# A change to a kernel

A Trainium2 kernel in raw Bass. Each change is traced through the code before it is run; then its result is given, and at the end why.

## The inputs

From the reference program:

~~~python
D_MODEL = 1024
BATCH = 1
SEQ = 256
DEPTH = 2
N_MIXERS = 3
D_FF = 2816
N_SUB = 3
EPS = 1e-6
A_HEADS = 8
A_DK = D_MODEL // A_HEADS
A_DV = D_MODEL // A_HEADS
A_CHUNK = 64
B_HEADS = 8
B_DH = D_MODEL // (2 * B_HEADS)
B_ROT = B_DH // 4
ROPE_THETA = 500000.0
Q_BLOCK = 128
C_WIDTH = 3
N_A = (DEPTH + 2) // N_MIXERS
N_B = (DEPTH + 1) // N_MIXERS
N_C = DEPTH // N_MIXERS
HEAD_DIM = 64
NSA_HEADS = 8
NSA_KV_GROUPS = 2
NSA_HPG = NSA_HEADS // NSA_KV_GROUPS
NSA_WIDTH = NSA_HEADS * HEAD_DIM
KV_WIDTH = NSA_KV_GROUPS * HEAD_DIM
CMP_BLOCK = 32
CMP_STRIDE = 16
CMP_HIDDEN = 128
SEL_BLOCK = 64
SEL_TOPK = 16
WINDOW = 512
GM_GROUPS = 8
GM_CHUNK = 128
GM_WIDTH = GM_GROUPS * HEAD_DIM
N_BRANCH = 2
ROPE_THETA_2 = 10000.0
NEG = -1e30
FORCE = 1e4
IN_SIZES = [NSA_WIDTH, 6 * KV_WIDTH, 3 * NSA_HEADS, 2 * GM_WIDTH, D_MODEL, D_MODEL]
IN_WIDTH = sum(IN_SIZES)
IN_SPLITS = np.cumsum(IN_SIZES)[:-1].tolist()
_drawn_inputs = setup_inputs
def setup_inputs(seed=0):
    out = dict(first_inputs(seed))
    for name, value in second_inputs(seed + 1).items():
        if name != "x":
            out[name + "_2"] = value
    return out
def setup_inputs(seed=0):
    import zlib
    import numpy as np
    out = dict(_drawn_inputs(seed))
    spreads = {}
    factors = {'a_onorm': 4.339,
     'b_qk_g': 5.111,
     'b_subln': 54.256,
     'cmp_pe_2': 52.242,
     'gm_ln_g_2': 61.268,
     'gm_ln_b_2': 69.567,
     'gm_bs_2': 46.308,
     'cmp_w1_2': 3.975,
     'cmp_w2_2': 3.597,
     'ffn_w_in_2': 3.253,
     'ffn_w_out_2': 3.278}
    for name, (base, spread) in spreads.items():
        noise = np.random.default_rng([zlib.crc32(name.encode()), seed]).standard_normal(out[name].shape)
        drawn = base * np.exp(spread * noise) if base else spread * noise
        out[name] = __import__('jax').numpy.asarray(drawn.astype(out[name].dtype))
    for name, factor in factors.items():
        out[name] = (out[name] * factor).astype(out[name].dtype)
    return out
~~~

## The kernel

This version passes the check below. Parts that the changes do not touch are left out, as marked.

~~~python
import math
from contextlib import ExitStack
import concourse.bass as bass
from concourse import mybir
F32 = mybir.dt.float32
F32R = mybir.dt.float32r
I32 = mybir.dt.int32
ACT = mybir.ActivationFunctionType
ALU = mybir.AluOpType
AX = mybir.AxisListType.X
P = 128
S = 256
NT = S // P
D = 1024
ND = D // P
F = 2816
CF = 256
NF = F // CF
PIECE = 2048
RING = 3
ADA_RING = 2
ARENA = 13312
MODS = 9 * ND
EPS = 1e-6
# ... lines 25 to 49 left out
    def next(self, sem, by=1):
        name = label(sem)
        self.n[name] = self.n.get(name, 0) + by
        per = self.per.get(name, 0) if self.i is not None else 0
        return self.i * per + self.n[name] if per else self.n[name]
    def enter(self, i, per):
        self.i, self.per, self.before = i, {label(s): k for s, k in per}, dict(self.n)
# ... lines 57 to 66 left out
def build(nc, T, out, upto=99):
    with ExitStack() as ctx:
        def sb(name, shape, dt=F32):
            return ctx.enter_context(nc.sbuf_tensor(name, shape, dt))
        def sem(name):
            return ctx.enter_context(nc.semaphore(name))
        PY = ctx.enter_context(nc.psum_tensor("PY", [P, 4, 512], F32))
        GU = ctx.enter_context(nc.psum_tensor("GU", [P, 2, 512], F32))
        TM = ctx.enter_context(nc.psum_tensor("TM", [P, 2, 512], F32))
        PYt = PY[:, :, :].rearrange("p b (d s) -> p (b d) s", d=2)
        raw = sb("raw", [P, RING, PIECE])
        wH = sb("wH", [P, RING, PIECE], F32R)
        wL = sb("wL", [P, RING, PIECE], F32R)
# ... lines 80 to 82 left out
        xn = sb("xn", [P, NT, D])
        xH = sb("xH", [P, ND, S], F32R)
        xL = sb("xL", [P, ND, S], F32R)
# ... lines 86 to 88 left out
        gB = sb("gB", [P, D])
# ... lines 90 to 93 left out
        mod = sb("mod", [P, 4 * MODS])
# ... lines 95 to 100 left out
        ang = sb("ang", [P, 2, NT, 8])
        wrap = sb("wrap", [P, 2, NT, 8])
# ... lines 103 to 112 stand in the diff
        shf = sh[:, :, :, :].rearrange("p a t f -> p (a t f)")
        k_, q_, b_ = (M[:, n * D:(n + 1) * D] for n in range(3))
        E = [M[:, n * D:(n + 1) * D] for n in (3, 4, 5)]
        att = M[:, 6 * D:7 * D].rearrange("p (h s) -> p h s", s=P)
        attX = M[:, 7 * D:7 * D + 512].rearrange("p (h s) -> p h s", s=P)
# ... lines 118 to 166 left out
        GUf = GU[:, :, :].rearrange("p b n -> p (b n)")
        PAf = PY[:, 0:2, :].rearrange("p b n -> p (b n)")
        PBf = PY[:, 2:4, :].rearrange("p b n -> p (b n)")
        TMf = TM[:, :, :].rearrange("p b n -> p (b n)")
        s_const = sem("s_const")
        s_ones = sem("s_ones")
        s_raw = [sem(f"s_raw{i}") for i in range(RING)]
        s_high = sem("s_high")
        s_split = sem("s_split")
        s_eaten = sem("s_eaten")
# ... lines 177 to 183 left out
        s_cs = sem("s_cs")
        s_x = sem("s_x")
# ... lines 186 to 191 stand in the diff
        s_modf1 = sem("s_modf1")
        s_xh = sem("s_xh")
        s_xl = sem("s_xl")
        s_scl = sem("s_scl")
        s_gcol = sem("s_gcol")
        s_gp = sem("s_gp")
        s_gb = sem("s_gb")
# ... lines 199 to 249 left out
        PHASES = [(l, j) for l in range(4) for j in range(3)][:upto]
        PIECES = [20, 16, 26, 26]
# ... lines 252 to 259 left out
        def _(sp):
            t = Tally()
            def load(view, k0, nk, lo, width):
                slot = t.next("piece") % RING
                sp.wait_ge(s_split, t.next(s_split))
                dst = raw[:, slot, 0:nk * width].rearrange("p (k n) -> p k n", k=nk)
                for q in range(2):
                    sp.dma_start(dst[:, q * nk // 2:(q + 1) * nk // 2, :],
                                 view[:, k0 + q * nk // 2:k0 + (q + 1) * nk // 2, lo:lo + width]
                                 ).then_inc(s_raw[slot], 16)
            def load_up(l, j, c, q):
                names, i = LAYERS[l]
                v = T[names["wi"]][i, j // 2].rearrange("(k p) (two f) -> p k two f", p=P, two=2)
                slot = t.next("piece") % RING
                sp.wait_ge(s_split, t.next(s_split))
                dst = raw[:, slot, :].rearrange("p (k two f) -> p k two f", k=4, two=2)
                for g in range(2):
                    sp.dma_start(dst[:, :, g, :], v[:, 4 * q:4 * q + 4, g, bass.ds(c * CF, CF)]
                                 ).then_inc(s_raw[slot], 16)
            def load_down(l, j, c):
                names, i = LAYERS[l]
                v = T[names["wo"]][i, j // 2].rearrange("(c k p) n -> c p k n", p=P, k=2)
                slot = t.next("piece") % RING
                sp.wait_ge(s_split, t.next(s_split))
                dst = raw[:, slot, :].rearrange("p (k n) -> p k n", k=2)
                for k in range(2):
                    sp.dma_start(dst[:, k, :], v[bass.ds(c, 1), :, k, :].rearrange("c p n -> p (c n)")
                                 ).then_inc(s_raw[slot], 16)
            def load_ada(l, c, q):
                names, i = LAYERS[l]
                v = T[names["ada"]][i].rearrange("(k p) n -> p k n", p=P)
                slot = t.next("ada") % ADA_RING
                sp.wait_ge(s_adafree, t.next(s_adafree))
                sp.dma_start(ada[:, slot, :].rearrange("p (k n) -> p k n", k=4),
                             v[:, 4 * q:4 * q + 4, bass.ds(c * 512, 512)]).then_inc(s_ada[slot], 16)
            def ffn(l, j):
                load_up(l, j, 0, 0)
                load_up(l, j, 0, 1)
                la, c0, turns = ada_turns(l, j)
                def loop(first, count, with_ada):
                    with sp.Fori(0, count) as i:
                        t.enter(i, [(s_split, 3), ("piece", 3), (s_adafree, 2 * with_ada), ("ada", 2 * with_ada)])
                        load_up(l, j, first + i, 0)
                        if with_ada:
                            load_ada(la, c0 + i, 0)
                        load_up(l, j, first + i, 1)
                        if with_ada:
                            load_ada(la, c0 + i, 1)
                        load_down(l, j, first + i - 1)
# ... lines 309 to 315 stand in the diff
                load_down(l, j, NF - 1)
            sp.dma_start(rows[0:16, 0, :], T["vec_rows"][0:16, :]).then_inc(s_const, 16)
            sp.dma_start(cst[:, :], T["table"]).then_inc(s_const, 16)
            sp.dma_start(rows[16:P, 0, :], T["vec_rows"][16:P, :]).then_inc(s_const, 16)
            sp.dma_start(rows[0:64, 5, :], T["cmp_pe_2"].rearrange("l j (k two) d -> (l j k) (two d)", two=2)
# ... lines 321 to 330 left out
            sp.dma_start(x[:, :, :], T["x"][0].rearrange("(t p) d -> p t d", p=P)).then_inc(s_const, 16)
# ... lines 332 to 334 left out
            for l, j in PHASES:
# ... lines 336 to 346 left out
                elif l == 1:
                    for name, halves in (("b_w_in", 6), ("b_w_out", 2)):
                        w = T[name][0].rearrange("(k p) n -> p k n", p=P)
                        for h in range(halves):
                            load(w, 0, 4, h * 512, 512)
# ... lines 352 to 358 stand in the diff
                                         T["cmp_w1_2"][i, k].rearrange("(l two) d f -> two d l f", two=2)[two]
                                         ).then_inc(s_w1, 16)
                    sp.dma_start(w2_[:, :, :], T["cmp_w2_2"][i].rearrange("j f d -> f j d")).then_inc(s_w1, 16)
                    sp.dma_start(ws_, T["gm_ws_2"][i].rearrange("g t s -> t g s")).then_inc(s_gm, 16)
                    for k, name in enumerate(("gm_ln_g_2", "gm_ln_b_2")):
                        sp.dma_start(ln_[:, k, :], T[name][i].unsqueeze(0).broadcast_to([P, 512])).then_inc(s_gm, 16)
# ... lines 365 to 371 left out
                    w = T["w_out_2"][i].rearrange("(k p) n -> p k n", p=P)
                    for h in range(2):
# ... lines 374 to 383 stand in the diff
        def _(act):
            t = Tally(done=RING)
            def cut(words=PIECE):
                slot = t.next("piece") % RING
# ... lines 388 to 416 stand in the diff
            def hidden_high():
                act.wait_ge(s_ht, t.next(s_ht))
                act.activation(hH[:, :, :].rearrange("p f s -> p (f s)"), TM[:, 0, :], ACT.Copy).then_inc(s_hh, 1)
            def ffn(l, j):
                norm(l, j)
                silu_gate()
                def loop(count):
# ... lines 424 to 431 stand in the diff
                    t.leave(count)
                _, _, turns = ada_turns(l, j)
                if turns:
                    loop(turns)
# ... lines 436 to 442 stand in the diff
                act.activation(dst, src, ACT.Square).then_inc(s_sq, 1)
            def head_root(n):
                act.wait_ge(s_hvar, t.next(s_hvar))
                act.activation(st8[:, 1, 0:n], st8[:, 0, 0:n], ACT.Sqrt).then_inc(s_hsd, 1)
            def evacuate(dst, src, func=ACT.Copy):
                act.wait_ge(s_eaten, t.next("done", 2))
                act.activation(dst, src, func).then_inc(s_readA, 1)
            def chained(instruction):
                instruction.then_inc(s_act, 1)
                act.wait_ge(s_act, t.next(s_act))
            def high_out(dst, src):
                act.wait_ge(s_ot, t.next(s_ot))
# ... lines 455 to 461 stand in the diff
                    act.activation(k_, GUf, ACT.Sigmoid, scale=-1.0)
                    act.activation(E[0], GUf, ACT.Abs).then_inc(s_key, 1)
                    if grp == 0:
                        cut()
                    act.wait_ge(s_eaten, t.next("done", 2))
# ... lines 467 to 471 left out
                    act.activation(E[0], E[0], ACT.Ln, bias=1.0).then_inc(s_ln, 1)
# ... lines 473 to 494 left out
            def high_bank(b):
                act.wait_ge(s_ot, t.next(s_ot))
                act.activation(xH2[:, b, :], PY[:, b, :], ACT.Copy).then_inc(s_xh, 1)
            def exponentials(u, width):
                act.wait_ge(s_max, t.next(s_max))
                for m in range(4):
                    ins = act.activation(p_[u % 2][:, m, 0:width], p_[u % 2][:, m, 0:width], ACT.Exp,
                                         bias=stu[:, u % 2, m:m + 1], accum_out=stu[:, u % 2, 4 + m:5 + m])
                ins.then_inc(s_exp, 1)
            def weights_out(u, width):
# ... lines 505 to 517 stand in the diff
                    act.activation(sq_, banks, ACT.Square).then_inc(s_sq, 1)
                    head_root(16)
# ... lines 520 to 523 left out
                    act.activation(dst, TMf, ACT.Copy).then_inc(s_aT, 1)
# ... lines 525 to 542 left out
                t.next("done", 4)
            def turned(dst, src):
                act.wait_ge(s_ot, t.next(s_ot))
# ... lines 546 to 552 stand in the diff
                act.wait_ge(s_ot, t.next(s_ot))
                src = TMf.rearrange("p (m s) -> p m s", s=S)
                dst = cT_.rearrange("p j g s -> p (j g) s")
                act.activation(dst[0:64], src[0:64], ACT.Copy)
                act.activation(dst[64:P, :, 0:S - 1], src[64:P, :, 1:S], ACT.Copy).then_inc(s_aT, 1)
                cut()
                cut()
                act.wait_ge(s_eaten, t.next("done", 6))
# ... lines 561 to 573 left out
                act.activation(mv_[:, :, 1], mv_[:, :, 1], ACT.Sqrt).then_inc(s_bns, 1)
# ... lines 575 to 597 left out
                for u in range(8):
# ... lines 599 to 602 left out
                    if tile:
                        act.activation(aT2[u % 2], TMf, ACT.Copy).then_inc(s_aT, 1)
                    else:
                        act.activation(aT2[u % 2][:, 0:512], TM[:, u % 2, :], ACT.Copy).then_inc(s_aT, 1)
                    if u == 4:
                        act.wait_ge(s_o, t.next(s_o))
                        act.activation(yo_[:, 0, :], GU[:, 0, :], ACT.Copy).then_inc(s_readA, 1)
                act.wait_ge(s_o, t.next(s_o))
                act.activation(yo_[:, 1, :], GU[:, 1, :], ACT.Copy).then_inc(s_readA, 1)
# ... lines 612 to 619 left out
                cut()
# ... lines 621 to 629 stand in the diff
                    hgrn()
                elif l == 1:
# ... lines 632 to 642 stand in the diff
            def chained(instruction):
                instruction.then_inc(s_dve, 1)
                dve.wait_ge(s_dve, t.next(s_dve))
            def cut(words=PIECE):
                slot = t.next("piece") % RING
                dve.wait_ge(s_high, t.next(s_high))
                dve.tensor_tensor(wL[:, slot, 0:words], raw[:, slot, 0:words], wH[:, slot, 0:words],
                                  ALU.subtract).then_inc(s_split, 1)
            def ada_products(l, q):
                slot = t.next("ada") % ADA_RING
                dve.wait_ge(s_ada[slot], t.next(s_ada[slot], 16))
# ... lines 654 to 664 left out
            def ada_store(l, c):
# ... lines 666 to 677 stand in the diff
                gate = mod[:, m + 2 * ND:m + 3 * ND]
                if l < 2:
                    chained(dve.tensor_scalar(gcol[:, :], gate, 1.0, factor, ALU.add, ALU.mult))
                else:
                    chained(dve.tensor_scalar(gcol[:, :], gate, factor, None, ALU.mult))
                dve.tensor_copy(shf.rearrange("p (d n) -> p d n", n=P),
                                bc(gcol[:, :].unsqueeze(2), [P, ND, P])).then_inc(s_gcol, 1)
# ... lines 685 to 704 stand in the diff
            def hidden_low():
# ... lines 706 to 723 stand in the diff
                    with dve.Fori(0, count) as i:
                        per = [("piece", 3), (s_high, 3), (s_silu, 1), (s_hh, 1)]
                        if with_ada:
                            per += [("ada", 2), (s_dve, 9), (s_modp, 1)] + [(s, 16) for s in s_ada]
                        t.enter(i, per)
# ... lines 729 to 738 stand in the diff
                            ada_store(la, c0 + i)
                    t.leave(count)
                if turns:
                    loop(turns, 1)
# ... lines 743 to 749 stand in the diff
                dve.tensor_scalar(st8[:, 0, 0:groups], st8[:, 2, 0:groups], 1.0 / width, EPS,
                                  ALU.mult, ALU.add).then_inc(s_hvar, 1)
                dve.wait_ge(s_hsd, t.next(s_hsd))
                chained(dve.reciprocal(st8[:, 3, 0:groups], st8[:, 1, 0:groups]))
                chained(dve.tensor_tensor(spread, src, bc(st8[:, 3, 0:groups].unsqueeze(2), [P, groups, width]),
                                          ALU.mult))
            def low_out(dst, src, high):
                dve.wait_ge(s_xh, t.next(s_xh))
                dve.tensor_tensor(dst, src, high, ALU.subtract).then_inc(s_xl, 1)
            def exponents(n, e):
                if n < 8:
# ... lines 761 to 768 left out
                    dve.tensor_tensor(e4[:, :, 0, :], ref, b4[:, :, 0, :], ALU.subtract).then_inc(s_expo, 1)
# ... lines 770 to 775 left out
                dve.tensor_tensor(e4[:, :, 3, :], e4[:, :, 3, :], bc(b4[:, :, 2, 63:64], [P, 4, 64]),
                                  ALU.add).then_inc(s_expo, 1)
# ... lines 778 to 783 left out
            def select(n):
# ... lines 785 to 792 left out
                    ins = dve.tensor_copy(attX, src[:, 0:4, :])
# ... lines 794 to 801 stand in the diff
                    dve.tensor_scalar(b_, GUf, 0.0, None, ALU.min).then_inc(s_readD, 1)
# ... lines 803 to 839 left out
            def low_bank(b):
                dve.wait_ge(s_xh, t.next(s_xh))
                dve.tensor_tensor(xL2[:, b, :], PY[:, b, :], xH2[:, b, :], ALU.subtract).then_inc(s_xl, 1)
# ... lines 843 to 867 left out
            def mask_and_max(u, tile, banks):
                dve.wait_ge(s_score, t.next(s_score))
                src, dst, width = banks.rearrange("p (m s) -> p m s", s=S), p_[u % 2], P * (tile + 1)
                if tile:
                    dve.tensor_scalar(dst[:, :, 0:P], src[:, :, 0:P], 0.125, None, ALU.mult)
                dve.scalar_tensor_tensor(dst[:, :, tile * P:width], src[:, :, tile * P:width], 0.125,
                                         bc(causal.unsqueeze(1), [P, 4, P]), ALU.mult, ALU.add).then_inc(s_scored, 1)
# ... lines 875 to 877 left out
            def difference(u, tile):
                width, stt = P * (tile + 1), stu[:, u % 2, :]
# ... lines 880 to 893 left out
            def rotate(x1, x2, cos, sin, y1, y2, tmp):
# ... lines 895 to 898 left out
                dve.tensor_tensor(y1, tmp[0], tmp[1], ALU.subtract)
# ... lines 900 to 907 stand in the diff
                shape = [P, NT, 8, 8]
                for c in range(4):
                    banks = GUf if c % 2 == 0 else PAf
# ... lines 911 to 948 left out
            def gated(u, tile):
                width, stt = P * (tile + 1), stu[:, u % 2, :]
# ... lines 951 to 958 left out
                for m in range(4):
                    ins = dve.tensor_scalar(a2_[u % 2][:, m, 0:width], p_[u % 2][:, m, 0:width],
# ... lines 961 to 968 stand in the diff
                    dve.tensor_copy(cd_[:, i], bc(GU[:, i, 0:256].rearrange("p (m n) -> p m n", n=64).unsqueeze(2),
                                                  [P, 4, 2, 64]))
                dve.tensor_copy(v2_[:, 0], GU[:, :, 384:512])
                keys_rotated(GU[:, :, 256:384], 0).then_inc(s_on, 1)
# ... lines 973 to 976 left out
                dve.wait_ge(s_eaten, t.next("done", 2))
# ... lines 978 to 993 left out
                keys_rotated(GU[:, :, 0:128], 1).then_inc(s_on, 1)
# ... lines 995 to 1015 left out
                dve.tensor_scalar(mv_[:, :, 1], mv_[:, :, 1], EPS, None, ALU.add).then_inc(s_bnv, 1)
# ... lines 1017 to 1025 left out
                dve.tensor_tensor(vg_, vg_, bc(ln_[:, 1:2, :], [P, NT, 512]), ALU.add).then_inc(s_vn, 1)
# ... lines 1027 to 1060 left out
                dve.tensor_tensor(pcf, pcf, spread(0), ALU.subtract).then_inc(s_cx, 1)
# ... lines 1062 to 1083 left out
                for h in range(2):
                    cols_h = slice(h * 512, (h + 1) * 512)
                    dve.wait_ge(s_eaten, t.next("done", 14 if h == 0 else 2))
                    dve.tensor_tensor(xn[:, :, cols_h], GU[:, :, :], sg_[0][:, :, cols_h], ALU.mult)
                    chained(dve.tensor_tensor(y_, PY[:, 0:2, :], sg_[1][:, :, cols_h], ALU.mult))
                    dve.tensor_tensor(xn[:, :, cols_h], xn[:, :, cols_h], y_, ALU.add).then_inc(s_merged, 1)
# ... lines 1090 to 1104 left out
            dve.memset(ones[:, :], 1.0).then_inc(s_ones, 1)
            dve.sem_inc(s_split, RING)
            dve.sem_inc(s_adafree, ADA_RING)
            dve.wait_ge(s_cs, 1)
            chained(dve.tensor_copy(cols[:, :], TM[:, 0, 0:P]))
            chained(dve.tensor_copy(peT[:, :], TM[:, 0, P:P + 64]))
            dve.wait_ge(s_col, 2)
            chained(dve.tensor_copy(bT[:, :], TM[:, 1, 0:4 * MODS]))
            for c in range(ADA_FIRST):
# ... lines 1114 to 1122 stand in the diff
                    hgrn()
                elif l == 1:
# ... lines 1125 to 1143 stand in the diff
            def times_three(outs, aH, aL, wh, wl, first, last):
                n = len(outs)
                for i in range(n):
                    pe.matmul(outs[i], aH, wh[i], start=first, stop=False)
                for i in range(n):
                    pe.matmul(outs[i], aH, wl[i], start=False, stop=False)
                for i in range(n):
                    ins = pe.matmul(outs[i], aL, wh[i], start=False, stop=last)
                return ins
            def gate_broadcast():
                pe.wait_ge(s_gcol, t.next(s_gcol))
                for d in range(ND):
# ... lines 1156 to 1181 stand in the diff
                        ins = pe.transpose(TM[:, 0, f * S + i * P:f * S + (i + 1) * P],
                                           sh[:, 1, i, f * P:(f + 1) * P], ident)
                ins.then_inc(s_ht, 1)
            def down(first, last):
                slot = t.next("piece") % RING
                pe.wait_ge(s_split, t.next(s_split))
                pe.wait_ge(s_hl, t.next(s_hl))
                for i in range(NT):
                    for f in range(2):
                        a = slice(i * P, (i + 1) * P)
                        halves = [slice(f * D + h * 512, f * D + (h + 1) * 512) for h in range(2)]
# ... lines 1193 to 1198 stand in the diff
                for k in range(4):
# ... lines 1200 to 1209 stand in the diff
                    turn_hidden()
                    up(1)
                    if with_ada:
# ... lines 1213 to 1223 left out
                rest = NF - 1 - max(turns, 1)
                if rest:
                    loop(rest, False)
# ... lines 1227 to 1250 stand in the diff
                        o = banks[:, n * S:(n + 1) * S]
                        pe.matmul(o, wH[:, slot, w], xH[:, d, :], start=(d == 0 and n % 2 == 0), stop=False,
                                  skip_group_check=True)
                        pe.matmul(o, wH[:, slot, w], xL[:, d, :], start=False, stop=False, skip_group_check=True)
# ... lines 1255 to 1268 stand in the diff
                    pe.wait_ge(s_readD, t.next(s_readD))
                    by_token(banks, 0)
                    by_token(banks, 1)
# ... lines 1272 to 1314 left out
                pe.wait_ge(s_xl, t.next(s_xl, 2))
# ... lines 1316 to 1318 left out
            def scores(u, tile, keys, heads, queries=qT):
                banks = (PBf if u % 2 == 0 else PAf).rearrange("p (m s) -> p m s", s=S)
# ... lines 1321 to 1328 left out
            def turn_weights(u, tile, maps):
                pe.wait_ge(s_a, t.next(s_a))
                for h in range(2):
                    for k in range(tile + 1):
                        n = h * (tile + 1) + k
# ... lines 1334 to 1347 stand in the diff
                pe.wait_ge(s_aT, t.next(s_aT))
                keys = lambda h: kT[:, h, :]
# ... lines 1350 to 1375 left out
                pe.wait_ge(s_xl, t.next(s_xl, 4))
# ... lines 1377 to 1390 left out
            def turn_tiles(dst, src):
                for d in range(4):
                    for i in range(NT):
# ... lines 1394 to 1406 stand in the diff
                pe.wait_ge(s_readD, t.next(s_readD))
                chunk(A, width=280)
# ... lines 1409 to 1475 left out
                pe.wait_ge(s_xl, t.next(s_xl))
# ... lines 1477 to 1516 left out
                pe.wait_ge(s_xl, t.next(s_xl))
# ... lines 1518 to 1528 left out
                pe.wait_ge(s_xl, t.next(s_xl, 4))
# ... lines 1530 to 1532 left out
            pe.sem_inc(s_eaten, RING)
# ... lines 1534 to 1536 left out
            pe.transpose(TM[:, 0, P:P + 64], rows[0:64, 5, :], ident[0:64, 0:64]).then_inc(s_col, 1)
# ... lines 1538 to 1597 left out
~~~

## The check

Each version is built for the chip and then run in the instruction-level simulator with its race detector on. The run must end, and the outputs must be finite and agree with the reference within bounds. A version can fail by a data race, a semaphore race, a deadlock, NaN or inf, wrong values, a read of memory that it has not written, or a refusal by the build. The simulator fills memory that was never written with NaN and refuses most reads of bytes that still belong to an earlier tile.

## Change 1, to the kernel above

~~~diff
--- before.py
+++ after.py
@@ -103,10 +103,13 @@
         lam = sb("lam", [P, 8])
         ones = sb("ones", [P, 1])
         st = sb("st", [P, 8])
+        rstd = sb("rstd", [P, NT])
         scl = sb("scl", [P, ND])
         gcol = sb("gcol", [P, ND])
         M = sb("M", [P, ARENA])
-        modf = M[:, 0:2 * D].rearrange("p (b n) -> p b n", b=4)
+        modf = M[:, 0:2 * D].rearrange("p (t d s) -> p t d s", t=NT, d=ND)
+        diag = M[:, 2 * D:2 * D + NT * P].rearrange("p (t s) -> p t s", t=NT)
+        PT = PY[:, :, :].rearrange("p (t b) (d s) -> p t (b d) s", t=NT, s=P)
         xH2 = xH[:, :, :].rearrange("p (b d) s -> p b (d s)", d=2)
         xL2 = xL[:, :, :].rearrange("p (b d) s -> p b (d s)", d=2)
         ident = cst[:, C_ID:C_ID + P]
@@ -186,6 +189,7 @@
         s_ss = sem("s_ss")
         s_var = sem("s_var")
         s_sd = sem("s_sd")
+        s_y = sem("s_y")
         s_xn = sem("s_xn")
         s_xt = sem("s_xt")
         s_modf0 = sem("s_modf0")
@@ -309,7 +313,7 @@
                     t.leave(count)
                 if turns:
                     if l == 2 and j == 2:
-                        sp.wait_ge(s_x, 3 * l + 2)
+                        sp.wait_ge(s_x, NT * (3 * l + 2))
                     loop(1, turns, 1)
                 if turns < NF - 1:
                     loop(1 + turns, NF - 1 - turns, 0)
@@ -352,7 +356,7 @@
                             load(w, 4, 4, h * 512, 512)
                 else:
                     i = l - 2
-                    sp.wait_ge(s_x, 3 * l - 1)
+                    sp.wait_ge(s_x, NT * (3 * l - 1))
                     for k in range(2):
                         for two in range(2):
                             sp.dma_start(w1_[k].rearrange("p (l f) -> p l f", f=P)[two * 64:(two + 1) * 64],
@@ -374,10 +378,10 @@
                         load(w, 0, 4, h * 512, 512)
                         load(w, 4, 4, h * 512, 512)
             if len(PHASES) == 12:
-                sp.wait_ge(s_x, 11)
+                sp.wait_ge(s_x, NT * 11)
                 sp.dma_start(ln_, T["final_g_2"].unsqueeze(0).broadcast_to([P, D])
                              .rearrange("p (a n) -> p a n", a=2)).then_inc(s_const, 16)
-            sp.wait_ge(s_x, len(PHASES) + (len(PHASES) == 12))
+            sp.wait_ge(s_x, NT * (len(PHASES) + (len(PHASES) == 12)))
             sp.dma_start(out[0].rearrange("(t p) d -> p t d", p=P), x[:, :, :]).then_inc(s_out, 16)
             sp.wait_ge(s_out, 16)
         @block.scalar
@@ -388,29 +392,42 @@
                 act.wait_ge(s_raw[slot], t.next(s_raw[slot], 32))
                 act.wait_ge(s_eaten, t.next(s_eaten))
                 act.activation(wH[:, slot, 0:words], raw[:, slot, 0:words], ACT.Copy).then_inc(s_high, 1)
-            def squares_and_roots(first=False):
+            def root_table():
+                act.activation(st[:, 7:8], ones[:, :], ACT.Sqrt)
+            def root(i, first=False):
                 if not first:
                     act.wait_ge(s_x, t.next(s_x))
+                act.activation(xn[:, i, :], x[:, i, :], ACT.Square, accum_out=st[:, i:i + 1]).then_inc(s_ss, 1)
+                act.wait_ge(s_var, t.next(s_var))
+                act.activation(st[:, 4 + i:5 + i], st[:, 2 + i:3 + i], ACT.Sqrt).then_inc(s_sd, 1)
+            def norm(l, j):
+                m = (3 * l + j) * 3 * ND
+                root_table()
+                act.wait_ge(s_scl, t.next(s_scl))
                 for i in range(NT):
-                    act.activation(xn[:, i, :], x[:, i, :], ACT.Square, accum_out=st[:, i:i + 1]).then_inc(s_ss, 1)
-                act.wait_ge(s_var, t.next(s_var))
-                act.activation(st[:, 4:6], st[:, 2:4], ACT.Sqrt).then_inc(s_sd, 1)
-            def norm(l, j):
-                squares_and_roots((l, j) == PHASES[0])
+                    root(i, (l, j) == PHASES[0])
+                    toks = slice(i * P, (i + 1) * P)
+                    def high(b):
+                        act.activation(xH[:, 2 * b:2 * b + 2, toks], modf[:, i, 2 * b:2 * b + 2, :],
+                                       ACT.Copy).then_inc(s_xh, 1)
+                    def modulate(b):
+                        for d in (2 * b, 2 * b + 1):
+                            ins = act.activation(modf[:, i, d, :], PT[:, i, d, :], ACT.Identity,
+                                                 bias=mod[:, m + d:m + d + 1], scale=scl[:, d:d + 1])
+                        ins.then_inc(s_modf1, 1)
+                    act.wait_ge(s_modf0, t.next(s_modf0))
+                    high(0)
+                    act.wait_ge(s_xt, t.next(s_xt, 2))
+                    modulate(2)
+                    act.wait_ge(s_modf0, t.next(s_modf0))
+                    high(1)
+                    modulate(3)
+                    act.wait_ge(s_modf1, t.next(s_modf1, 1))
+                    high(2)
+                    act.wait_ge(s_modf1, t.next(s_modf1, 1))
+                    high(3)
                 act.wait_ge(s_gp, t.next(s_gp))
-                act.activation(gB[:, :], TM[:, :, :].rearrange("p b n -> p (b n)"), ACT.Copy).then_inc(s_gb, 1)
-                act.wait_ge(s_scl, t.next(s_scl))
-                m = (3 * l + j) * 3 * ND
-                for b in (1, 3):
-                    act.wait_ge(s_xt, t.next(s_xt, 2))
-                    for d in (2 * b, 2 * b + 1):
-                        ins = act.activation(modf[:, b, (d % 2) * S:(d % 2 + 1) * S], PYt[:, d, :], ACT.Identity,
-                                             bias=mod[:, m + d:m + d + 1], scale=scl[:, d:d + 1])
-                    ins.then_inc(s_modf1, 1)
-                    act.wait_ge(s_modf0, t.next(s_modf0))
-                    act.activation(xH2[:, b - 1, :], modf[:, b - 1, :], ACT.Copy).then_inc(s_xh, 1)
-                    act.wait_ge(s_modf1, t.next(s_modf1))
-                    act.activation(xH2[:, b, :], modf[:, b, :], ACT.Copy).then_inc(s_xh, 1)
+                act.activation(gB[:, :], TMf, ACT.Copy).then_inc(s_gb, 1)
             def silu_gate():
                 act.wait_ge(s_eaten, t.next("done", 2))
                 act.activation(sh[:, 0, :, :], GU[:, :, 0:CF], ACT.Silu).then_inc(s_silu, 1)
@@ -424,8 +441,8 @@
                     with act.Fori(0, count) as i:
                         t.enter(i, [("piece", 3), (s_eaten, 3), ("done", 3), (s_ht, 1)] + [(s, 32) for s in s_raw])
                         cut()
+                        hidden_high()
                         cut()
-                        hidden_high()
                         cut()
                         silu_gate()
                         t.next("done")
@@ -436,7 +453,6 @@
                 if turns < NF - 1:
                     loop(NF - 1 - turns)
                 hidden_high()
-                cut()
                 t.next("done")
             def head_norm(src, dst):
                 act.wait_ge(s_o, t.next(s_o))
@@ -455,7 +471,6 @@
                 act.activation(dst, src, ACT.Copy).then_inc(s_xh, 1)
             def hgrn():
                 norm(0, 1)
-                cut()
                 cut()
                 for grp in range(2):
                     act.wait_ge(s_eaten, t.next("done", 2))
@@ -505,13 +520,12 @@
                 act.wait_ge(s_at, t.next(s_at))
                 act.activation(aT[u % 2][:, 0:width], TM[:, u % 2, 0:width], ACT.Copy).then_inc(s_aT, 1)
             def diff():
+                norm(1, 1)
+                cut()
                 act.wait_ge(s_trig, 1)
                 act.activation(lam[:, 2:4], lam[:, 0:2], ACT.Exp)
                 act.activation(ang[:, :, :, :].rearrange("p a t n -> p (a t n)"),
                                ang[:, :, :, :].rearrange("p a t n -> p (a t n)"), ACT.Sin).then_inc(s_trigd, 1)
-                norm(1, 1)
-                cut()
-                cut()
                 for c in range(4):
                     banks = GUf if c % 2 == 0 else PAf
                     act.wait_ge(s_eaten, t.next("done", 2))
@@ -546,7 +560,6 @@
                 act.activation(dst, src, ACT.Copy).then_inc(s_aT, 1)
             def nsa(l):
                 norm(l, 1)
-                cut()
                 cut()
                 cut(4 * 280)
                 cut(4 * 280)
@@ -621,9 +634,9 @@
                 t.next("done", 8)
             act.wait_ge(s_col, 1)
             act.activation(cs[:, :], TM[:, 0, 0:2 * ND], ACT.Silu).then_inc(s_cs, 1)
-            cut()
-            cut()
             for n, (l, j) in enumerate(PHASES):
+                for _ in range(3):
+                    cut()
                 if j != 1:
                     ffn(l, j)
                 elif l == 0:
@@ -632,11 +645,9 @@
                     diff()
                 else:
                     nsa(l)
-                if n + 1 < len(PHASES):
-                    cut()
-                    cut()
             if len(PHASES) == 12:
-                squares_and_roots()
+                for i in range(NT):
+                    root(i)
         @block.vector
         def _(dve):
             t = Tally(done=RING)
@@ -666,12 +677,13 @@
                 dve.wait_ge(s_modp, t.next(s_modp))
                 at = l * MODS + 4 * c
                 chained(dve.tensor_tensor(mod[:, bass.ds(at, 4)], TM[:, 1, 0:4], bT[:, bass.ds(at, 4)], ALU.add))
-            def tile_roots():
-                dve.wait_ge(s_ss, t.next(s_ss, NT))
-                dve.tensor_scalar(st[:, 2:4], st[:, 0:2], 1.0 / D, EPS, ALU.mult, ALU.add).then_inc(s_var, 1)
+            def root(i):
+                dve.wait_ge(s_ss, t.next(s_ss))
+                dve.tensor_scalar(st[:, 2 + i:3 + i], st[:, i:i + 1], 1.0 / D, EPS, ALU.mult, ALU.add
+                                  ).then_inc(s_var, 1)
                 dve.wait_ge(s_sd, t.next(s_sd))
-                chained(dve.reciprocal(st[:, 6:8], st[:, 4:6]))
-            def norm(l, j):
+                chained(dve.reciprocal(rstd[:, i:i + 1], st[:, 4 + i:5 + i]))
+            def columns(l, j):
                 m = (3 * l + j) * 3 * ND
                 g = 2 * ND + (3 * l + j) * ND
                 factor = 0.5 if j != 1 else 1.0
@@ -685,20 +697,40 @@
                 dve.scalar_tensor_tensor(scl[:, :], mod[:, m + ND:m + 2 * ND], 1.0, cols[:, g:g + ND],
                                          ALU.add, ALU.mult).then_inc(s_scl, 1)
                 dve.wait_ge(s_scl, t.next(s_scl))
-                tile_roots()
+            def gated_output(i):
+                chained(dve.tensor_tensor(xn[:, i, :], PY[:, 2 * i:2 * i + 2, :].rearrange("p b n -> p (b n)"),
+                                          gB[:, :], ALU.mult))
+            def add_output(i):
+                dve.tensor_tensor(x[:, i, :], x[:, i, :], xn[:, i, :], ALU.add).then_inc(s_x, 1)
+            def boundary(l, j, pieces):
+                m = (3 * l + j) * 3 * ND
+                columns(l, j)
+                if pieces:
+                    dve.wait_ge(s_gb, t.next(s_gb))
+                    dve.wait_ge(s_y, t.next(s_y))
+                    gated_output(0)
+                    add_output(0)
                 for i in range(NT):
-                    dve.tensor_scalar(xn[:, i, :], x[:, i, :], st[:, 6 + i:7 + i], None,
-                                      ALU.mult).then_inc(s_xn, 1)
-                for b in (0, 2):
-                    dve.wait_ge(s_xt, t.next(s_xt, 1 + b // 2))
-                    for d in (2 * b, 2 * b + 1):
-                        ins = dve.tensor_scalar(modf[:, b, (d % 2) * S:(d % 2 + 1) * S], PYt[:, d, :],
-                                                scl[:, d:d + 1], mod[:, m + d:m + d + 1], ALU.mult, ALU.add)
-                    ins.then_inc(s_modf0, 1)
-                t.next(s_xt)
-                for b in range(4):
-                    dve.wait_ge(s_xh, t.next(s_xh))
-                    dve.tensor_tensor(xL2[:, b, :], modf[:, b, :], xH2[:, b, :], ALU.subtract).then_inc(s_xl, 1)
+                    toks = slice(i * P, (i + 1) * P)
+                    root(i)
+                    dve.tensor_scalar(diag[:, i, :], ident, rstd[:, i:i + 1], None, ALU.mult).then_inc(s_xn, 1)
+                    if pieces and i == 0:
+                        dve.wait_ge(s_eaten, t.next("done", pieces))
+                        gated_output(1)
+                    dve.wait_ge(s_xt, t.next(s_xt))
+                    for b in range(2):
+                        for d in (2 * b, 2 * b + 1):
+                            ins = dve.tensor_scalar(modf[:, i, d, :], PT[:, i, d, :], scl[:, d:d + 1],
+                                                    mod[:, m + d:m + d + 1], ALU.mult, ALU.add)
+                        ins.then_inc(s_modf0, 1)
+                    t.next(s_xt)
+                    for b in range(4):
+                        dve.wait_ge(s_xh, t.next(s_xh))
+                        dve.tensor_tensor(xL[:, 2 * b:2 * b + 2, toks], modf[:, i, 2 * b:2 * b + 2, :],
+                                          xH[:, 2 * b:2 * b + 2, toks], ALU.subtract).then_inc(s_xl, 1)
+                        if pieces and i == 0 and b == 1:
+                            add_output(1)
+                cut()
             def hidden():
                 dve.wait_ge(s_silu, t.next(s_silu))
                 dve.tensor_tensor(sh[:, 1, :, :], sh[:, 0, :, :], GU[:, :, CF:2 * CF], ALU.mult).then_inc(s_h, 1)
@@ -706,18 +738,7 @@
                 dve.wait_ge(s_hh, t.next(s_hh))
                 dve.tensor_tensor(hL[:, :, :].rearrange("p f s -> p (f s)"), TM[:, 0, :],
                                   hH[:, :, :].rearrange("p f s -> p (f s)"), ALU.subtract).then_inc(s_hl, 1)
-            def residual(pieces):
-                dve.wait_ge(s_gb, t.next(s_gb))
-                dve.wait_ge(s_eaten, t.next("done", pieces))
-                for i in range(NT):
-                    ins = dve.tensor_tensor(xn[:, i, :], PY[:, 2 * i:2 * i + 2, :].rearrange("p b n -> p (b n)"),
-                                            gB[:, :], ALU.mult)
-                    if i == NT - 1:
-                        chained(ins)
-                dve.tensor_tensor(x[:, :, :], x[:, :, :], xn[:, :, :], ALU.add).then_inc(s_x, 1)
-                dve.wait_ge(s_x, t.next(s_x))
             def ffn(l, j):
-                norm(l, j)
                 hidden()
                 la, c0, turns = ada_turns(l, j)
                 def loop(count, with_ada):
@@ -729,10 +750,9 @@
                         cut()
                         if with_ada:
                             ada_products(la, 0)
-                        cut()
-                        if with_ada:
                             ada_products(la, 1)
                         hidden_low()
+                        cut()
                         cut()
                         hidden()
                         if with_ada:
@@ -743,7 +763,6 @@
                 if turns < NF - 1:
                     loop(NF - 1 - turns, 0)
                 hidden_low()
-                cut()
             def head_norm(src, groups, width, spread, sq):
                 dve.wait_ge(s_sq, t.next(s_sq))
                 chained(dve.tensor_reduce(st8[:, 2, 0:groups], sq, AX, ALU.add))
@@ -794,8 +813,6 @@
                 ins.then_inc(s_sel, 1)
                 dve.wait_ge(s_sel, t.next(s_sel))
             def hgrn():
-                norm(0, 1)
-                cut()
                 cut()
                 for grp in range(2):
                     dve.wait_ge(s_key, t.next(s_key))
@@ -900,8 +917,6 @@
                 return dve.tensor_tensor(y2, tmp[2], tmp[3], ALU.add)
             def diff():
                 lambda_and_angles()
-                norm(1, 1)
-                cut()
                 cut()
                 q16 = qk_.rearrange("p (g n) -> p g n", n=64)
                 q4 = qk_.rearrange("p (t g n) -> p t g n", t=NT, n=64)
@@ -961,8 +976,6 @@
                                             stt[:, 12 + m:13 + m], None, ALU.mult)
                 ins.then_inc(s_a, 1)
             def nsa(l):
-                norm(l, 1)
-                cut()
                 cut()
                 dve.wait_ge(s_eaten, t.next("done", 2))
                 for i in range(NT):
@@ -1114,9 +1127,11 @@
                 ada_products(0, 0)
                 ada_products(0, 1)
                 ada_store(0, c)
-            cut()
-            cut()
+            pieces = 0
             for n, (l, j) in enumerate(PHASES):
+                cut()
+                cut()
+                boundary(l, j, pieces)
                 if j != 1:
                     ffn(l, j)
                 elif l == 0:
@@ -1125,19 +1140,21 @@
                     diff()
                 else:
                     nsa(l)
-                if n + 1 < len(PHASES):
-                    cut()
-                    cut()
-                residual(3 * NF if j != 1 else PIECES[l] - (22 if l > 1 else 0))
+                pieces = 3 * NF if j != 1 else PIECES[l] - (22 if l > 1 else 0)
+            dve.wait_ge(s_gb, t.next(s_gb))
+            dve.wait_ge(s_y, t.next(s_y))
+            gated_output(0)
+            add_output(0)
+            dve.wait_ge(s_eaten, t.next("done", pieces))
+            gated_output(1)
+            add_output(1)
             if len(PHASES) == 12:
-                tile_roots()
                 dve.wait_ge(s_const, 16 * (N_CONST + 1))
                 fg = ln_.rearrange("p a n -> p (a n)")
                 for i in range(NT):
-                    ins = dve.scalar_tensor_tensor(x[:, i, :], x[:, i, :], st[:, 6 + i:7 + i], fg, ALU.mult, ALU.mult)
-                    if i == 0:
-                        chained(ins)
-                ins.then_inc(s_x, 1)
+                    root(i)
+                    dve.scalar_tensor_tensor(x[:, i, :], x[:, i, :], rstd[:, i:i + 1], fg, ALU.mult, ALU.mult
+                                             ).then_inc(s_x, 1)
         @block.tensor
         def _(pe):
             t = Tally(s_split=RING)
@@ -1156,26 +1173,32 @@
                     ins = pe.matmul(TM[:, d // 4, (d % 4) * P:(d % 4 + 1) * P], shf[:, d * P:(d + 1) * P], ident,
                                     start=True, stop=True)
                 ins.then_inc(s_gp, 1)
-            def norm(l, j):
+            def turn_x(i):
+                pe.wait_ge(s_xn, t.next(s_xn))
+                for d in range(ND):
+                    ins = pe.matmul(PT[:, i, d, :], x[:, i, d * P:(d + 1) * P], diag[:, i, :], start=True, stop=True)
+                    if d % 4 == 3:
+                        ins.then_inc(s_xt, 1)
+            def norm_and_first():
                 gate_broadcast()
-                pe.wait_ge(s_xn, t.next(s_xn, NT))
-                for d in range(ND):
-                    for i in range(NT):
-                        ins = pe.transpose(PYt[:, d, i * P:(i + 1) * P], xn[:, i, d * P:(d + 1) * P], ident)
-                    if d % 2:
-                        ins.then_inc(s_xt, 1)
-            def up(q, fresh=False):
-                slot = t.next("piece") % RING
-                pe.wait_ge(s_split, t.next(s_split))
+                turn_x(0)
+                slots = [t.next("piece") % RING for _ in range(2)]
+                pe.wait_ge(s_split, t.next(s_split, 2))
                 for i in range(NT):
-                    for k in range(4):
-                        if fresh and i == 0 and k % 2 == 0:
+                    toks = slice(i * P, (i + 1) * P)
+                    for d in range(ND):
+                        if d % 2 == 0:
                             pe.wait_ge(s_xl, t.next(s_xl))
-                        d = 4 * q + k
-                        a, b = slice(i * P, (i + 1) * P), slice(k * 512, (k + 1) * 512)
-                        ins = times_three([GU[:, i, :]], xH[:, d, a], xL[:, d, a], [wH[:, slot, b]], [wL[:, slot, b]],
-                                          d == 0, d == ND - 1)
-                ins.then_inc(s_eaten, 1)
+                        slot, b = slots[d // 4], slice(d % 4 * 512, (d % 4 + 1) * 512)
+                        ins = times_three([GU[:, i, :]], xH[:, d, toks], xL[:, d, toks], [wH[:, slot, b]],
+                                          [wL[:, slot, b]], d == 0, d == ND - 1)
+                        if i == 1 and d % 4 == 3:
+                            ins.then_inc(s_eaten, 1)
+                        if i == 0 and d == 5:
+                            turn_x(1)
+                pe.wait_ge(s_gb, t.next(s_gb))
+            def up(q):
+                by_token([GU[:, i, :] for i in range(NT)], q)
             def turn_hidden():
                 for i in range(NT):
                     for f in range(2):
@@ -1193,6 +1216,8 @@
                         ins = times_three([PY[:, 2 * i + h, :] for h in range(2)], hH[:, f, a], hL[:, f, a],
                                           [wH[:, slot, b] for b in halves], [wL[:, slot, b] for b in halves],
                                           first and f == 0, last and f == 1)
+                    if last and i == 0:
+                        ins.then_inc(s_y, 1)
                 ins.then_inc(s_eaten, 1)
             def ada_sums():
                 pe.wait_ge(s_acc, t.next(s_acc))
@@ -1200,10 +1225,7 @@
                     ins = pe.matmul(TM[:, 1, k:k + 1], acc[:, k * P:(k + 1) * P], ones[:, :], start=True, stop=True)
                 ins.then_inc(s_modp, 1)
             def ffn(l, j):
-                norm(l, j)
-                up(0, True)
-                up(1, True)
-                pe.wait_ge(s_gb, t.next(s_gb))
+                norm_and_first()
                 def turn(with_ada, first=False):
                     pe.wait_ge(s_h, t.next(s_h))
                     up(0)
@@ -1227,24 +1249,22 @@
                 pe.wait_ge(s_h, t.next(s_h))
                 turn_hidden()
                 down(False, True)
-            def by_token(banks, q, fresh=False, width=512, tiles=(0, ND - 1)):
+            def by_token(banks, q, width=512, tiles=(0, ND - 1), end=False):
                 slot = t.next("piece") % RING
                 pe.wait_ge(s_split, t.next(s_split))
                 for i in range(NT):
                     for k in range(4):
-                        if fresh and i == 0 and k % 2 == 0:
-                            pe.wait_ge(s_xl, t.next(s_xl))
                         d = 4 * q + k
                         a, b = slice(i * P, (i + 1) * P), slice(k * width, (k + 1) * width)
                         ins = times_three([banks[i]], xH[:, d, a], xL[:, d, a], [wH[:, slot, b]], [wL[:, slot, b]],
                                           d == tiles[0], d == tiles[1])
+                    if end and i == 0:
+                        ins.then_inc(s_y, 1)
                 ins.then_inc(s_eaten, 1)
-            def by_channel(banks, q, fresh=False):
+            def by_channel(banks, q):
                 slot = t.next("piece") % RING
                 pe.wait_ge(s_split, t.next(s_split))
                 for k in range(4):
-                    if fresh and k % 2 == 0:
-                        pe.wait_ge(s_xl, t.next(s_xl))
                     d = 4 * q + k
                     for n in range(4):
                         w = slice(k * 512 + n * P, k * 512 + (n + 1) * P)
@@ -1255,14 +1275,17 @@
                         ins = pe.matmul(o, wL[:, slot, w], xH[:, d, :], start=False, stop=(d == ND - 1),
                                         skip_group_check=True)
                 ins.then_inc(s_eaten, 1)
-            def project(q, h, fresh=False):
-                by_token([PY[:, 2 * i + h, :] for i in range(NT)], q, fresh)
+            def project(q, h):
+                by_token([PY[:, 2 * i + h, :] for i in range(NT)], q, end=(q == 1 and h == 1))
             def hgrn():
-                norm(0, 1)
+                gate_broadcast()
+                turn_x(0)
+                turn_x(1)
+                pe.wait_ge(s_xl, t.next(s_xl, 8))
                 pe.wait_ge(s_gb, t.next(s_gb))
                 A, B = [GU[:, i, :] for i in range(NT)], [PY[:, i, :] for i in range(NT)]
-                by_channel(GUf, 0, True)
-                by_channel(GUf, 1, True)
+                by_channel(GUf, 0)
+                by_channel(GUf, 1)
                 by_channel(PAf, 0)
                 by_channel(PAf, 1)
                 for banks in (A, B):
@@ -1334,14 +1357,13 @@
                         ins = pe.transpose(TM[:, u % 2, n * P:(n + 1) * P], a_[u % 2][:, h, k * P:(k + 1) * P], ident)
                 ins.then_inc(s_at, 1)
             def diff():
-                norm(1, 1)
-                pe.wait_ge(s_gb, t.next(s_gb))
+                norm_and_first()
                 A, B = [GU[:, i, :] for i in range(NT)], [PY[:, i, :] for i in range(NT)]
-                for c in range(6):
+                for c in range(1, 6):
                     if c > 1:
                         pe.wait_ge(s_readD, t.next(s_readD))
                     for q in range(2):
-                        by_token(B if c % 2 else A, q, c == 0)
+                        by_token(B if c % 2 else A, q)
                     if c:
                         turn_chunk(c - 1)
                 pe.wait_ge(s_readA, t.next(s_readA, 2))
@@ -1394,13 +1416,11 @@
                         ins = pe.transpose(dst[:, d * S + i * P:d * S + (i + 1) * P], src(i, d), ident)
                 ins.then_inc(s_ot, 1)
             def nsa(l):
-                norm(l, 1)
+                norm_and_first()
                 A, B = [GU[:, i, :] for i in range(NT)], [PY[:, i, :] for i in range(NT)]
-                def chunk(banks, fresh=False, width=512):
+                def chunk(banks, width=512):
                     for q in range(2):
-                        by_token([b[:, 0:width] for b in banks], q, fresh, width)
-                chunk(A, True)
-                pe.wait_ge(s_gb, t.next(s_gb))
+                        by_token([b[:, 0:width] for b in banks], q, width)
                 chunk(B)
                 pe.wait_ge(s_on, t.next(s_on))
                 turn_tiles(TMf, lambda i, m: cd_[:, i, m].rearrange("p c n -> p (c n)"))
~~~

### Trace

**Step 1. The hunks, in order.**
- Buffers: new `rstd`; `modf` reshaped to (t d s) on `M[:, 0:2D]`; new `diag` on `M[:, 2D:2D+256]`; `PT` views PY, with tile t on banks 2t and 2t+1.
- `s_y` is added.
- SP: every `s_x` threshold is multiplied by NT.
- ACT `norm` goes per tile. `root_table` reads `ones`. The `gB` copy moves to the end.
- ACT cuts: three before each phase instead of two. One is removed from each mixer and from the end of `ffn`. `hidden_high` moves up inside the loop. In `diff`, the Exp and Sin move after `norm`.
- DVE: `residual` and `norm` become `columns` and `boundary`. Two cuts come before `boundary` and one at its end. The loop is reordered, and the last residual follows the phase loop.
- PE: transposes become matmuls of `x` by `diag`. `norm_and_first` interleaves the first chunk, and `s_y` is raised after tile 0 of the last piece.

**Step 2. Is the new transpose right?** `pe.matmul(PT[:, i, d, :], x[:, i, d*P:...], diag[:, i, :])` gives x.T @ diag(rstd), which is [channel, token] already scaled. Operands are in SBUF and the output is 128 fp32 columns inside one bank. `x[:, i]` was written by `add_output(i)`. ACT waits for that `s_x` before raising `s_ss`, and DVE raises `s_xn` only after `s_ss`. The read is ordered.

**Step 3. PSUM sharing.** DVE takes d 0..3 (bank 2i) after the first `s_xt`, and ACT takes d 4..7 (bank 2i+1) after the second. `gated_output(0)` reads banks 0 and 1 after `s_y`, while PE finishes tile 1 in banks 2 and 3. `turn_x(1)` needs `s_xn` 2, which follows the chained `gated_output(1)`. The Trainium skill's PSUM page makes different banks safe together, so these pairs do not collide.

**Step 4. Counts.** Per phase, `s_xl` and `s_xh` rise by 8. `norm_and_first` waits 2 × 4 times, and `hgrn` waits `t.next(s_xl, 8)`. `s_x` rises 2 × 12 in the phases plus 2 at the end, making 26 = `NT * 13`. `s_gb` is raised 12 times and waited on by DVE 11 + 1 times. FFN cuts on ACT are 3 + 30 = 33 = 3·NF; on DVE they are 2 + 1 + 30. All agree.

**Step 5. Is `gB` overwritten early?** ACT copies it after all of tile 1's `high` calls. Those need `s_modf0` of tile 1, which DVE raises after `gated_output(1)`. Closed by that chain. TM is protected on PE by `pe.wait_ge(s_gb, ...)` at the end of `norm_and_first`.

**Step 6. Who orders `ones` for ACT?** `root_table` reads it before any `s_scl` wait. DVE's memset raises `s_ones`, for which no printed ACT line waits. ACT does wait for `s_col` from PE, but the lines just before that transpose are left out. A PE wait for `s_ones` there would order it; this stays open.

**Step 7. Do `diag` and the later loads into the arena overlap?** The offsets of `w1_`, `ws_` and `ln_` are left out, so nothing can be concluded.

**Step 8. The ordinary FFN's third cut.** SP loads up(0,0), up(0,1), and then in its loop up(1,0), up(1,1), down(0). ACT's third cut before the phase is therefore up(1,0), the first load of SP's loop. Its `s_eaten` wait needs the last piece of the previous phase eaten. PE can finish that without this phase's norm, because DVE cut that piece earlier. In the loop, ACT cuts up(1,1), runs `hidden_high`, then cuts down(0) and up(2,0). PE eats up(1,0) and turns the hidden tile before it needs up(1,1). No cycle arises for a phase whose SP has nothing else to wait for.

**Step 9. Does SP hold that third piece behind something this phase must produce?** In SP's `ffn`, after the two `load_up` calls of chunk 0:

`if l == 2 and j == 2: sp.wait_ge(s_x, NT * (3 * l + 2))`

The threshold is 2 × 8 = 16. The phase (2,2) has index 8, so 16 means both tiles' outputs of phases 0..7 have been added. The loop that loads up(1,0) stands after this wait.

Where does the sixteenth increment come from? Phases 0..6 give 14 by the end of `boundary(2, 1)`. `boundary(2, 2)` gives 15 with `add_output(0)`. The sixteenth is `add_output(1)`, under `if pieces and i == 0 and b == 1`. Before it, DVE passes `root(0)`, which waits for `s_ss`, and two waits for `s_xh`.

Both come from ACT's `norm(2, 2)`. ACT reaches that only after `for _ in range(3): cut()`, and the third cut executes `act.wait_ge(s_raw[slot], t.next(s_raw[slot], 32))` for up(1,0).

**Step 10. The cycle.** SP waits for `s_x` 16 before loading up(1,0). ACT waits for that load's `s_raw`. DVE stands in `root(0)` waiting for ACT's `s_ss`, with `s_x` at 15. PE passes `gate_broadcast` and stands in `turn_x(0)` on `s_xn`. No other printed line raises `s_x`, and no other engine performs ACT's Square.

In the old order, ACT cut only two pieces before `norm`, both loaded ahead of SP's wait. DVE's `residual` raised `s_x` without needing this phase's norm. The third cut moved ahead of the norm, while the second tile's add moved behind part of it; together they close the loop.

**Step 11. Is the wait reached?** It sits under `if turns:`, and the body of `ada_turns` is left out. A branch written for exactly (2, 2) has a purpose only if that phase has turns. The load also supports this: each layer has 72/4 = 18 chunks, and an FFN has at most NF − 1 = 10 trips, so most FFNs must carry some.

**Step 12. The other SP waits.** For l ≥ 2 mixers the threshold is `NT * (3 * l - 1)`, 10 at l = 2, passed during phase 5. The final `NT * 11` = 22 comes after all pieces are loaded. Neither holds back a piece of its own phase. In `diff`, ACT's fourth cut needs only PE's first chunk, so moving the Exp and Sin makes no cycle.

**Step 13. Weighing.** The cycle at phase (2,2) does not depend on timing once that phase has turns. The `ones` ordering and the arena offsets are only possible faults, resting on unseen lines. The forecast is a hang in phase 8, with SP, ACT, DVE and PE all waiting.

Verdict before the run: it deadlocks (chance of passing: 6 in 100).

### Result

The version deadlocked.

~~~text
DeadlockException: Deadlock detected!
simulate(): machine quiescent with 41 timeline(s) still parked — deadlock:
  core 0 I-10076: parked on SemWait { wait: SyncWait { sync_type: semaphore, id: 122, ant_name: Some("s_xn"), wait_mode: sem_ge_imm, wait_value: Some(17), wait_reg: None }, receive_overhead_ns: 29 }
  core 0 I-12152: parked on SemWait { wait: SyncWait { sync_type: semaphore, id: 96, ant_name: Some("barrier_Pool_Activation_PE_DVE_SP_gather"), wait_mode: sem_ge_imm, wait_value: Some(4), wait_reg: None }, receive_overhead_ns: 8 }
  core 0 I-2297: parked on SemWait { wait: SyncWait { sync_type: semaphore, id: 104, ant_name: Some("s_raw2"), wait_mode: sem_ge_imm, wait_value: Some(2464), wait_reg: None }, receive_overhead_ns: 4 }
  core 0 I-4878: parked on SemWait { wait: SyncWait { sync_type: semaphore, id: 118, ant_name: Some("s_ss"), wait_mode: sem_ge_imm, wait_value: Some(17), wait_reg: None }, receive_overhead_ns: 7 }
[cut]
~~~

## Trying a fix

Steps 9 and 10 found this cycle. `s_raw2` at 2464 is 77 loads of 32, piece 230: ACT's third cut in phase 8. `s_ss` and `s_xn` at 17 are DVE and PE at tile 0. The message is cut, so SP's line is missing.

~~~diff
--- before.py
+++ after.py
@@ -314,5 +314,5 @@
                 if turns:
                     if l == 2 and j == 2:
-                        sp.wait_ge(s_x, NT * (3 * l + 2))
+                        sp.wait_ge(s_x, NT * (3 * l + 1) + 1)
                     loop(1, turns, 1)
                 if turns < NF - 1:
~~~

Count 15 comes from `add_output(0)`, before `root(0)`, and needs `s_y` but no third cut. SP can then load up(1,0). PE raises `s_y` in the mixer's last projection, so any use of `ada` by the mixer likely precedes it, and the sixteenth increment follows the fifteenth on DVE. The risk is a left-out use of `ada` that only count 16 ordered, or a later fault in phases 8 to 11. Eight phases already ran clean, which weighs for passing. Chance of passing: 85 in 100.

The patched version passed the check.

The pass confirms that phase 8 no longer stalls and that the later phases meet no fault; it was not run on a chip. The patch cures the cycle and gives up no part of the change. SP no longer waits for the second tile's add; that any use of `ada` by the mixer precedes `s_y` rested on left-out lines. Another place to mend, not run here, is ACT, by taking the third cut of phase (2,2) after `norm`, at the price of that early cut.

## Why change 1 failed

The rule comes from the code: a wait must not stand ahead of work that its own increment needs. Before the change the same SP wait was harmless, for the reasons that step 10 gives. A chip would hang too, since these are the program's own waits; not run there.

The trace in hindsight. Steps 9 and 10 decided it: the second tile's add waits for this phase's norm, and ACT's third cut stands ahead of that norm.

One sentence of step 10 is too wide: besides `add_output`, the final `dve.scalar_tensor_tensor` also raises `s_x`. DVE reaches it after the phase loop, so the cycle stands. In step 4 "per phase" is too wide: 8 is the rise of `s_xl` and `s_xh` in each norm, and the mixers raise both further through helpers such as `low_out` and `high_out`. Step 2 leaves out phase 0, where SP's DMA writes `x` and `first` skips the wait for `s_x`.

Step 11 rested on the unprinted `ada_turns`; the deadlock and the pass of a patch that changes only a line under `if turns:` settle that phase (2,2) has turns. Steps 6 and 7 left `ones` and the arena offsets open. The patched version keeps both unchanged and met no fault there in the simulator.

To carry over. When a consumer's prefetch is moved ahead of work that a semaphore's increment needs, or the increment is moved behind that work, check every wait on that semaphore in the loading queue: none whose count includes that increment may stand before the load of the prefetched piece. A wait that stands in one phase only has to be checked by itself.
